# A change to a kernel

A Trainium2 kernel in raw Bass. Each change is traced through the code before it is run; then its result is given, and at the end why.

## The inputs

From the reference program:

~~~python
D_MODEL = 1024
BATCH = 1
SEQ = 512
DEPTH = 1
CHUNK = 64
N_LEFT_CHUNKS = 8
BAND = (N_LEFT_CHUNKS + 1) * CHUNK
A_HEADS = 8
A_HEAD_DIM = 64
A_WIDTH = A_HEADS * A_HEAD_DIM
REL_CLIP = 256
B_HEADS = 8
B_HEAD_DIM = 64
B_WIDTH = B_HEADS * B_HEAD_DIM
IDX_HEADS = 8
IDX_DIM = 32
TOPK_MAX = 256
Q_BLOCK = 128
ROPE_THETA = 500000.0
ROT_DIM_B = B_HEAD_DIM // 4
ROT_DIM_IDX = IDX_DIM // 4
EPS = 1e-6
NEG = -1e30
SPLIT_SIZES = (
    A_WIDTH, A_WIDTH, A_WIDTH, A_WIDTH,
    B_WIDTH, B_HEAD_DIM, B_HEAD_DIM, B_WIDTH,
    IDX_HEADS * IDX_DIM, IDX_DIM, IDX_HEADS,
    D_MODEL, D_MODEL,
)
IN_WIDTH = sum(SPLIT_SIZES)
DEPTH_2 = 2
N_MIXERS = 2
N_A_LAYERS = (DEPTH_2 + 1) // 2
N_B_LAYERS = DEPTH_2 // 2
HG_HEADS = 6
HG_KDIM = 128
HG_VDIM = 128
HG_CHUNK = 64
HG_F = HG_HEADS * HG_KDIM
HG_V = HG_HEADS * HG_VDIM
MLA_HEADS = 6
MLA_Q_LORA = 384
MLA_KV_LORA = 256
MLA_NOPE = 128
MLA_ROPE = 64
MLA_QK = MLA_NOPE + MLA_ROPE
MLA_VDIM = 128
ROPE_THETA_2 = 10000.0
MIX_W = 768
def setup_inputs(seed=0):
    out = dict(first_inputs(seed))
    for name, value in second_inputs(seed + 1).items():
        if name != "x":
            out[name + "_2"] = value
    return out
def setup_inputs(seed=0):
    import zlib
    import numpy as np
    out = dict(_drawn_inputs(seed))
    spreads = {}
    factors = {'norm_gain': 3.452,
     'b_merge': 8.0,
     'rel_bias': 5.569,
     'mix_norm_g_2': 3.402,
     'ffn_norm_g_2': 2.84,
     'mem_norm_g_2': 8.0,
     'mem_q_norm_g_2': 8.0,
     'mem_k_norm_g_2': 8.0,
     'conv_b_2': 2.913,
     'hg_lb_logits_2': 2.902,
     'hg_out_norm_g_2': 4.622,
     'mla_qa_norm_g_2': 8.0,
     'mla_kva_norm_g_2': 8.0,
     'mla_q_norm_g_2': 8.0,
     'mla_k_norm_g_2': 8.0}
    for name, (base, spread) in spreads.items():
        noise = np.random.default_rng([zlib.crc32(name.encode()), seed]).standard_normal(out[name].shape)
        drawn = base * np.exp(spread * noise) if base else spread * noise
        out[name] = __import__('jax').numpy.asarray(drawn.astype(out[name].dtype))
    for name, factor in factors.items():
        out[name] = (out[name] * factor).astype(out[name].dtype)
    return out
~~~

## The kernel

This version passes the check below. Parts that the changes do not touch are left out, as marked.

~~~python
import itertools
from contextlib import ExitStack
import numpy as np
import concourse.bass as bass
from concourse import mybir
F32 = mybir.dt.float32
F32R = mybir.dt.float32r
I32 = mybir.dt.int32
I8 = mybir.dt.int8
ALU = mybir.AluOpType
ACT = mybir.ActivationFunctionType
P = 128
TOK = 512
NT = TOK // P
D = 1024
KD = D // P
# ... lines 17 to 22 left out
DH = 64
NHEAD = 8
# ... lines 25 to 31 left out
RING = 4
SPLIT = 2
# ... lines 34 to 46 left out
        self.slabs, self.banks, self.kts, self.empties = slabs, banks, kts, empties
        self.done = slabs[-1] + 1
# ... lines 49 to 51 left out
    jobs, emptied, place, before, n, u, at_ = {}, [], [], [], 0, 0, 0
# ... lines 53 to 134 left out
JOBS, EMPTIED, PLACE, BEFORE, NSLAB = plan_stream()
NSLAB += SPLIT
HALVED = [1] + list(range(JOBS["mk01"].slabs[0], JOBS["qm00"].slabs[0] + 1)) + [JOBS["wo02"].slabs[0]]
# ... lines 138 to 141 left out
def plan_heads():
    plan, idx, groups = {}, 0, {}
    for group, names, parts, m, nt in (("mk", [f"mk{l}{k}" for l in range(2) for k in range(2)], 1, 2, MEM // P),
# ... lines 145 to 149 left out
        for a, name in enumerate(names):
# ... lines 151 to 157 left out
def spread_of(name):
    return HEADS[name][0] - 2 * (name[:2] in ("ho", "kn"))
def rooted(q):
    return q - (q > 5)
SCALED = [f"{g}{k}" for g in ("ga", "gb", "za", "zb") for k in range(KD if g[0] == "z" else 4)]
# ... lines 163 to 168 stand in the diff
WO0 = [6, 7, 0, 1, 2, 3, 4, 5]
_t1 = 6.28125
_t2 = float(np.round((2 * np.pi - _t1) * 2 ** 20) / 2 ** 20)
TURN = (_t1, _t2, float(2 * np.pi - _t1 - _t2))
HALFTURN = 3.1415925
ROUND = 12582912.0
def build(nc, stream, xt_in, memt_in, pars, convp, consts, rope_tabs, toep, masks8, resets, cz_in, pos_in, out):
    with ExitStack() as ctx:
        BASE = 16512
        KB = 1024
        def at(name, shape, kb, dt=F32):
            return nc.alloc_sbuf_tensor_at(name, shape, dt, offset=BASE + int(kb * KB))
        def bank(name):
            return ctx.enter_context(nc.psum_tensor(name, [P, TOK], F32))
        def sem(name):
            return ctx.enter_context(nc.semaphore(name))
# ... lines 185 to 187 left out
        RAW = at("RAW", [P, RING, SLAB], 48)
        WH = at("WH", [P, SPLIT, SLAB], 64, F32R)
        WL = at("WL", [P, SPLIT, SLAB], 72, F32R)
# ... lines 191 to 207 left out
        A0 = 115
        QA = at("QA", [P, 4, TOK], A0 + 0)
        KA = at("KA", [P, 4, TOK], A0 + 8)
        VA = at("VA", [P, NT, 512], A0 + 16)
        QB = at("QB", [P, 4, TOK], A0 + 24)
# ... lines 213 to 220 left out
        COSB = at("COSB", [P, TOK], A0 + 60)
        SINB = at("SINB", [P, TOK], A0 + 62)
        PT2 = at("PT2", [P, 2, TOK], A0 + 60)
        VB = at("VB", [P, NT, DH], A0 + 64)
        IW = at("IW", [P, NT, IDXH], A0 + 65)
        MB = at("MB", [P, 1152], A0 + 66)
# ... lines 227 to 232 stand in the diff
        YAL = at("YAL", [P, 4, TOK], A0 + 8, F32R)
        YBL = at("YBL", [P, 4, TOK], A0 + 16, F32R)
        YBH = at("YBH", [P, 4, TOK], A0 + 24, F32R)
        MH = at("MH", [P, KD, TOK], A0 + 32, F32R)
        ML = at("ML", [P, KD, TOK], A0 + 48, F32R)
# ... lines 238 to 245 left out
        YH = at("YH", [P, KD, TOK], A0 + 0, F32R)
# ... lines 247 to 283 left out
        QRS = [at(f"QRS{h}", [P, TOK], A0 + kb, F32R) for h, kb in enumerate((38, 40, 42, 84, 86, 70))]
# ... lines 285 to 287 left out
        QMS1 = [at(f"QMS1{p}", [P, 2, TOK], kb, F32R) for p, kb in enumerate((28, 44))]
        MKH1 = at("MKH1", [P, 4, MEM], A0 + 62, F32R)
        MKL1 = at("MKL1", [P, 4, MEM], A0 + 66, F32R)
        YLM = at("YLM", [P, 2, TOK], A0 + 68, F32R)
# ... lines 292 to 294 left out
        HALF = [slice(0, DH), slice(DH, P)]
# ... lines 296 to 310 left out
        def square_at(idx):
            if idx < KN0:
                return SQ[:, idx % 2, :]
            return (SQ[:, 0, :], SQ[:, 1, :], PB[:, 0, :], PB[:, 1, :])[(idx - KN0) % 4]
        GAIN2 = LBC[:, 8:16]
        GAINQK = LBC[:, 1:2]
# ... lines 317 to 322 stand in the diff
            c = COLS[name][0] + i
            return PAR[:, c:c + 1]
        raw_in = [sem(f"raw_in{i}") for i in range(RING)]
        hi_done = sem("hi_done")
        lo_done = sem("lo_done")
        hi_half = sem("hi_half")
# ... lines 329 to 331 left out
        dve_emptied = sem("dve_emptied")
# ... lines 333 to 364 left out
        qn_sum = sem("qn_sum")
        vb_turned = sem("vb_turned")
        acc_done = sem("acc_done")
        xh_done = sem("xh_done")
        xl_done = sem("xl_done")
        kb_high = sem("kb_high")
# ... lines 371 to 376 stand in the diff
        sum_made = sem("sum_made")
        x_back = sem("x_back")
        squared = sem("squared")
        scaled = sem("scaled")
        rot_done = sem("rot_done")
        turn_clear = sem("turn_clear")
        qb_turned = sem("qb_turned")
        roped = sem("roped")
# ... lines 385 to 455 left out
        def flipped(s):
            if s["kind"] == "m0":
                return TB[:, :].rearrange("p (e w) -> p e w", e=2), PT[:, 0, :].rearrange("p (e w) -> p e w", e=2)
            pt = (PT2 if s["kind"] in "ab" else PT3) if s["g"] // 2 % 2 else PT
            return DBS[:, 0:2, 0:s["w"]], pt[:, :, 0:s["w"]]
        def steps_a():
            for p in range(4):
                for i in range(NT):
                    for e in range(2):
# ... lines 465 to 471 stand in the diff
                                   kind="a", grp=p)
        def steps_b():
            for p in range(4):
                for i in range(NT):
                    for e in range(2):
# ... lines 477 to 479 left out
                        q = QS[:, h, P * i:P * i + P]
                        yield dict(qk=[(q, KBH[:, 0:w]), (q, KBL[:, 0:w])], w=w,
                                   bias=CHB if i == 0 else MB[:, off:off + w],
                                   v=[VB[:, s, :] for s in range(i + 1)],
                                   bank=OUT2[p % 2], o=OUT2[p % 2][r, P * i:P * i + P], first=(i == 0 and e == 0), last=(i == NT - 1 and e == 1),
                                   kind="b", grp=p)
        def steps_m(l):
            for p in range(2):
                for i in range(NT):
                    for e in range(2):
# ... lines 490 to 493 left out
                        qk = [(stack[:, P * i:P * i + P], k[:, h, :]) for k in k_parts]
                        yield dict(rq=RQM[:, c:c + 1], both=RQM[:, c - e:c - e + 2], qk=qk, w=MEM,
                                   bias=CZ[:, 0:MEM],
                                   v=[MVT[l][:, s, DH * h:DH * h + DH] for s in range(2)],
                                   bank=MOUT[l][p], o=MOUT[l][p][r, P * i:P * i + P], first=(i == 0 and e == 0), last=(i == NT - 1 and e == 1),
                                   kind=f"m{l}", grp=p)
        def steps_l():
            for j in range(0, MLH, 2):
                for i in range(NT):
                    for e in range(2):
# ... lines 504 to 506 left out
                        yield dict(rq=HR[:, GROUPS["qn"][0] % 2, c, :],
# ... lines 508 to 513 left out
                                   kind="l", grp=h)
# ... lines 515 to 523 left out
        for name, it in (("ab", list(steps_a()) + list(steps_b())), ("m0", list(steps_m(0))),
                         ("lm", list(steps_lm()))):
# ... lines 526 to 543 left out
        def _(sp):
# ... lines 545 to 556 left out
            with sp.Fori(1, NSLAB // RING) as it:
                for j in range(RING):
                    sp.wait_ge(lo_done, it * RING + (j - RING + 1))
                    sp.dma_start(RAW[:, j, :], stream[bass.ds(it * RING + j, 1)].rearrange("o p n -> (o p) n")
                                 ).then_inc(raw_in[j], 16)
            for n in range(NSLAB // RING * RING, NSLAB):
                sp.wait_ge(lo_done, n - RING + 1)
                sp.dma_start(RAW[:, n % RING, :], stream[n]).then_inc(raw_in[n % RING], 16)
            for m in range(KD):
                sp.wait_ge(dve_emptied, EMPTIED[JOBS[f"dn1{m}"].banks[0]][1])
# ... lines 567 to 569 left out
        def _(pool):
            def low(j, n):
                s = j % SPLIT
                pool.wait_ge(hi_done, n + 1)
                nc.gpsimd.tensor_tensor(WL[:, s, :], RAW[:, j, :], WH[:, s, :].bitcast(F32),
                                        ALU.subtract).then_inc(lo_done, 1)
            def lows(first, end):
                a, b = -(-first // RING), end // RING
                for n in range(first, a * RING):
                    low(n % RING, n)
                with pool.Fori(a, b) as it:
                    for j in range(RING):
                        low(j, it * RING + j)
                for n in range(b * RING, end):
                    low(n % RING, n)
            def low_in_halves(n):
                a, b = slice(0, SLAB // 2), slice(SLAB // 2, SLAB)
                pool.wait_ge(hi_half, HALVED.index(n) + 1)
                nc.gpsimd.tensor_tensor(WL[:, n % SPLIT, a], RAW[:, n % RING, a], WH[:, n % SPLIT, a].bitcast(F32),
                                        ALU.subtract).then_inc(lo_half, 1)
                pool.wait_ge(hi_done, n + 1)
                nc.gpsimd.tensor_tensor(WL[:, n % SPLIT, b], RAW[:, n % RING, b], WH[:, n % SPLIT, b].bitcast(F32),
                                        ALU.subtract).then_inc(lo_done, 1)
            s0 = JOBS["hg0"].slabs[0]
# ... lines 594 to 600 stand in the diff
            lows(HALVED[-2] + 1, s0 + 1)
            pool.wait_ge(decays_ready, 1)
            pool.wait_ge(exp_done, segments["m0"][-1][1]["g"] + 1)
            for h in range(HG):
                b = HB[:, h, :]
                for l in range(8):
# ... lines 607 to 609 left out
                    elif h:
                        pool.wait_ge(lv_x, 9 * h - 2 * (l == 0))
                    if l < 7:
# ... lines 613 to 616 left out
                        nc.gpsimd.tensor_tensor(ev[:, :, 1, :], bv[:, :, 1, :], ref, ALU.subtract)
                        nc.gpsimd.tensor_tensor(ev[:, :, 0, :], ref, bv[:, :, 0, :], ALU.subtract).then_inc(lv_e, 1)
                    else:
                        bv = b.rearrange("p (n m) -> p n m", m=P)
                        nc.gpsimd.tensor_tensor(e.rearrange("p (n m) -> p n m", m=P),
                                                bv[:, :, P - 1:P].broadcast_to([P, NT, P]), bv, ALU.subtract).then_inc(lv_e, 1)
                    if h and l == 7:
                        low((s0 + h + 1) % RING, s0 + h + 1)
                    if h == 1 and l == 1:
                        pool.wait_ge(lv_w, 10)
                        low((s0 + 1) % RING, s0 + 1)
            n = JOBS["wo02"].slabs[0]
            low((n - 1) % RING, n - 1)
            low_in_halves(n)
            def rope_key_low(h):
                pool.wait_ge(kr_high, h + 1)
                nc.gpsimd.tensor_tensor(KRL[:, h, :], KRD[:, h, :], KRH[:, h, :].bitcast(F32), ALU.subtract).then_inc(kr_low, 1)
            lows(n + 1, JOBS["uqn0"].slabs[0])
# ... lines 635 to 643 left out
        def _(pe):
            mm = nc.tensor.matmul
            def wait_empty(u):
                if BEFORE[u] is not None:
                    who, c = EMPTIED[BEFORE[u]]
                    pe.wait_ge(act_emptied if who == "act" else dve_emptied, c)
# ... lines 650 to 652 left out
            def feature_tiles(name, hi, lo, n=TOK, xready=None, inputs=None):
# ... lines 654 to 657 left out
                for k in range(job.kts):
                    sl = job.slabs[k // 8]
                    s, c = sl % SPLIT, slice(P * (k % 8), P * (k % 8) + P)
                    if sl in HALVED and k % 8 == 0:
                        pe.wait_ge(lo_half, HALVED.index(sl) + 1)
                    elif k % 8 == 0 or sl in HALVED and k % 8 == 4:
                        pe.wait_ge(lo_done, sl + 1)
                    if xready is not None:
                        pe.wait_ge(xl_done, xready + k + 1)
# ... lines 667 to 677 left out
            def packed_tiles(name, operands, part=None):
# ... lines 679 to 681 left out
                pe.wait_ge(lo_done, sl + 1)
                for a, (hi, lo) in enumerate(operands):
                    wait_empty(job.banks[a])
# ... lines 685 to 699 left out
            def token_tiles(name, hi, lo, n, tiles=NT, xready=None, part=None):
                job = JOBS[name]
                per = job.kts // len(job.slabs)
                for j, sl in enumerate(job.slabs):
                    s = sl % SPLIT
                    for kk in range(per):
                        k = j * per + kk
                        if sl in HALVED and kk == 0:
                            pe.wait_ge(lo_half, HALVED.index(sl) + 1)
                        elif kk == (per // 2 if sl in HALVED else 0):
                            pe.wait_ge(lo_done, sl + 1)
                        if xready is not None:
                            pe.wait_ge(xl_done, xready + k + 1)
                        for t in range(tiles):
                            if k == 0:
                                wait_empty(job.banks[t])
# ... lines 716 to 752 left out
            def attention(seg, banks_read, beside=None, pieces=lambda k: 2 * (k >= 2), third=(), turned=()):
                n, twos, late = len(seg), seg[0][0]["kind"] == "a", seg[0][0]["kind"] == "m1"
                def values_of(pair):
                    pe.wait_ge(pt_done, pair[0]["g"] // 2 + 1)
                    if pair[0]["first"] and pair[1]["left"]:
                        pe.wait_ge(o_out, pair[1]["left"])
                    nv = len(pair[0]["v"])
                    _, pt = flipped(pair[0])
                    for t in range(nv):
                        for e, s in enumerate(pair):
# ... lines 763 to 766 left out
                for k in range(n + 3 + late):
                    if k < n:
                        pair = seg[k]
                        if pair[0]["scored"] and "rq" in pair[0]:
                            pe.wait_ge(score_read, pair[0]["scored"] - SCALED0)
                        elif pair[0]["scored"]:
# ... lines 773 to 778 stand in the diff
                        if pair[0]["kind"] == "m1":
                            pe.wait_ge(mk_low, 4)
                            pe.wait_ge(qm_low, 4)
                        if pair[0]["kind"] == "l" and pair[0]["first"]:
                            pe.wait_ge(kr_low, pair[1]["grp"] + 1)
                            pe.wait_ge(qr_low, pair[1]["grp"] + 1)
                        parts = range(len(pair[0]["qk"]))
                        for a, s in ([(a, s) for s in pair for a in parts] if pair[0]["kind"] == "m1" else itertools.product(parts, pair)):
                            last = mm(s["score"][:, 0:s["w"]], *s["qk"][a], start=(a == 0), stop=(a == len(s["qk"]) - 1))
                            if a == len(s["qk"]) - 1:
# ... lines 789 to 797 left out
                    if 2 <= k < n + 2:
                        pair = seg[k - 2]
                        if pair[0]["g"]:
                            pe.wait_ge(pt_done, pair[0]["g"] // 2)
                        tb, _ = flipped(pair[0])
                        for wait in turned if k == 2 else ():
                            pe.wait_ge(*wait)
                        for e, s in enumerate(pair):
# ... lines 806 to 809 left out
            def rotate(r, mat, src, ready):
                pe.wait_ge(*ready)
                if r >= 2:
                    pe.wait_ge(roped, r - 1 if r < 8 else r)
# ... lines 814 to 868 left out
            pe.wait_ge(roped, 4)
# ... lines 870 to 884 left out
            pe.wait_ge(*emptied("ka3", dve_emptied))
            pe.wait_ge(*emptied("va"))
# ... lines 887 to 984 left out
            first, second = (feature_tiles(f"wo0{k}", lambda j: YH[:, WO0[j], :],
                                           lambda j: YL[:, YLSLOT[WO0[j]], :] if WO0[j] < HG else YLM[:, WO0[j] - HG, :],
                                           inputs=output_ready) for k in range(2))
            def output_spread(a):
                pe.wait_ge(*((ho_out, 4), (ho_out, 5), emptied("hg4", dve_emptied), (lv_cp, 59), (lv_cp, 60), (ho_out, 6))[a])
# ... lines 990 to 995 left out
            for h in range(HG):
                tiles = GATE_AT.get(h, [1, 2, 3, 4, 5, 7, 7, 8])
                for l in range(10):
                    if l:
                        level(h, l)
                    if h and l == 6:
                        if h == 1:
                            pe.wait_ge(*emptied("hg0", dve_emptied))
# ... lines 1004 to 1097 left out
            def turn(k):
# ... lines 1099 to 1103 left out
            pe.wait_ge(*emptied("ckv1", dve_emptied))
# ... lines 1105 to 1113 left out
            pe.wait_ge(*emptied("cq2", dve_emptied))
# ... lines 1115 to 1144 left out
            pe.wait_ge(roped, 12)
# ... lines 1146 to 1158 left out
        def _(act):
            A = nc.scalar.activation
            split_next = [0]
            def high(n, turn=0, turns=0):
                if n >= SPLIT:
                    act.wait_ge(slab_used, turn * turns + (n - SPLIT + 1))
                act.wait_ge(raw_in[n % RING], turn * (16 * turns // RING) + 16 * (n // RING + 1))
                if n in HALVED:
                    A(WH[:, n % SPLIT, 0:SLAB // 2], RAW[:, n % RING, 0:SLAB // 2], ACT.Copy).then_inc(hi_half, 1)
                    A(WH[:, n % SPLIT, SLAB // 2:], RAW[:, n % RING, SLAB // 2:], ACT.Copy).then_inc(hi_done, 1)
                else:
                    A(WH[:, n % SPLIT, :], RAW[:, n % RING, :], ACT.Copy).then_inc(hi_done, 1)
# ... lines 1171 to 1178 left out
            def job_ready(name):
                split_past(name)
                act.wait_ge(slab_used, JOBS[name].done)
# ... lines 1182 to 1199 left out
            def late_tile(k, dk, b, gain, final=None):
# ... lines 1201 to 1207 left out
                A(flat(X[:, dk, :]), DB[b][:, :], ACT.Copy).then_inc(x_back, 1)
# ... lines 1209 to 1225 left out
            def attention(seg, after=None, ending=None, outputs=False):
                n = len(seg)
                def high_out(pair):
                    for s in pair:
                        if s["last"]:
                            act.wait_ge(pv_done, s["g"] // 2 + 1)
                            A(YH1[:, s["grp"] + 6 * (s["kind"] == "m1"), :], s["bank"][:, :], ACT.Copy).then_inc(o_high, 1)
                for k in range(n + 1):
# ... lines 1234 to 1245 left out
                    if k >= 1:
# ... lines 1247 to 1252 left out
                        A(pt, tb, ACT.Copy).then_inc(pt_done, 1)
# ... lines 1254 to 1277 left out
            A(SQ[0:72, 1, :], DB[JOBS["vbiw"].bank()][0:72, :], ACT.Copy).then_inc(act_emptied, 1)
# ... lines 1279 to 1292 left out
            for a in range(P // IDXD):
                A(IK[IDXD * a:IDXD * a + IDXD, :], both[DH:DH + IDXD, :], ACT.Copy)
            for half in HALF:
                last = A(KBT[half, :], both[0:DH, :], ACT.Copy)
# ... lines 1297 to 1300 left out
            for i in range(1, NT):
                w = P * (i + 1)
                for h in range(IDXH):
# ... lines 1304 to 1307 left out
                    n += 1
                    if n in (4, 8):
                        split_past(f"qa{n // 4 + 1}")
                    elif n % 4 == 0:
                        split_past(f"ka{n // 4 - 3}")
            act.wait_ge(roped, 4)
# ... lines 1314 to 1322 stand in the diff
                else:
                    split_past("va")
# ... lines 1325 to 1330 stand in the diff
                for to, at_ in ((DH * h, DH * h + 8), (DH * h + 8, DH * h)):
                    act.dma_start(QBT[to:to + 8, :, :], QB[at_:at_ + 8, :, :]).then_inc(qb_turned, 16)
            def scaled_evac(name, *args, **kw):
                split_past(name)
                act.wait_ge(xscaled, SCALED.index(name) + 1)
                evac(name, *args, **kw)
            def query_high(p):
                act.wait_ge(roped, 5 + p)
                for e, r in enumerate(HALF):
# ... lines 1340 to 1355 stand in the diff
            scaled_evac("za7", ZA[:, 7, :], ACT.Identity, bias=col("bm0", 7))
            act.wait_ge(act_emptied, EMPTIED[JOBS["za7"].banks[0]][1])
            act.wait_ge(pv_done, segments["ab"][-1][0]["g"] // 2 + 1)
            for a in range(2):
                act.dma_start(MRAW[a][:, :, :], memt_in[:, 4 * a:4 * a + 4, :]).then_inc(mem_in, 16)
            act.dma_start(X[:, :, :], xt_in.rearrange("k p n -> p k n")).then_inc(x_again, 16)
# ... lines 1362 to 1390 left out
            def memory_squares(l):
                for k in range(2):
                    act.wait_ge(dve_emptied, EMPTIED[JOBS[f"mk{l}{k}"].banks[0]][1])
# ... lines 1394 to 1408 left out
            act.wait_ge(act_emptied, EMPTIED[JOBS["qm01"].banks[0]][1])
            for k in range(2):
                head_square(HEADS[f"qm0{k}"][1][0], QM[:, k, :])
            for k in range(HG):
# ... lines 1413 to 1420 left out
                if k in (1, 2):
                    A(QMS0[HALF[k - 1], k - 1:4:2, :], QM[HALF[k - 1], :, :], ACT.Copy).then_inc(qm0_high, 1)
                if k in (3, 4):
                    act.wait_ge(hs_done, HEADS["mk01"][0] + 1)
                    for half in (HALF[k - 3], HALF[4 - k]):
                        A(MKH0[half, k - 3:4:2, :], MKT[0][HALF[k - 3], :, :], ACT.Copy).then_inc(mk0_high, 1)
            for k in range(HG):
                if k == 4:
                    split_past("hq0")
                act.wait_ge(act_emptied, EMPTIED[JOBS[f"hf{k}"].banks[0]][1])
# ... lines 1431 to 1439 left out
            def next_slab(s):
# ... lines 1441 to 1445 left out
                if s["g"] % 2 and k == 3:
                    act.wait_ge(slab_used, JOBS["hv0"].done)
# ... lines 1448 to 1456 left out
            act.wait_ge(slab_used, JOBS["hv1"].done)
            values(1, (0, 1))
            act.wait_ge(act_emptied, EMPTIED[JOBS["hv1"].banks[1]][1])
# ... lines 1460 to 1462 left out
            def head_out(h):
                act.wait_ge(ho_mm, h + 1)
                A(HQ[:, h, :], OB[:, :], ACT.Copy).then_inc(ho_out, 1)
# ... lines 1466 to 1472 left out
            def output_high(h, bank_):
                act.wait_ge(out_made, h + 1)
                A(YH[:, h, :], bank_, ACT.Copy).then_inc(yh_made, 1)
# ... lines 1476 to 1513 left out
            def tail(l, ni):
# ... lines 1515 to 1520 left out
                with act.Fori(0, FF // 2) as it:
                    for jj in range(2):
# ... lines 1523 to 1531 left out
                        act.wait_ge(dve_emptied, it * 4 + (EMPTIED[u0 + 2 * jj][1]))
# ... lines 1533 to 1548 left out
            def evacuated(name, t=0):
                act.wait_ge(act_emptied, EMPTIED[JOBS[name].banks[t]][1])
# ... lines 1551 to 1566 left out
            for h in range(3):
                act.wait_ge(ukn_part, h + 1)
                A(KN[:, h, :], DB[JOBS["ukn0"].bank(h)], ACT.Copy).then_inc(act_emptied, 1)
# ... lines 1570 to 1579 left out
            for e, r in enumerate(HALF):
                for half in (r, HALF[1 - e]):
                    A(MKH1[half, e:4:2, :], MKT[1][r, :, :], ACT.Copy).then_inc(mk_high, 1)
            evac("qm11", QM1[:, 1, :])
            evacuated("qm11")
            for p in range(2):
                for e, r in enumerate(HALF):
                    A(QMS1[p][r, e, :], QM1[r, p, :], ACT.Copy).then_inc(qm_high, 1)
# ... lines 1588 to 1625 left out
            def head_values(k):
                act.wait_ge(slab_used, JOBS[f"uv{k}"].done)
# ... lines 1628 to 1643 left out
        def _(dve):
# ... lines 1645 to 1662 left out
            def first_scaled(name):
                dve.wait_ge(slab_used, JOBS[name].done)
                b = DB[JOBS[name].bank()]
                V.tensor_tensor(b, b, ROOT0[:, :], ALU.mult).then_inc(xscaled, 1)
            def first_out(name, dst, scale=1.0):
                dve.wait_ge(slab_used, JOBS[name].done)
                V.scalar_tensor_tensor(dst, DB[JOBS[name].bank()], scale, ROOT0[:, :], ALU.mult, ALU.mult).then_inc(dve_emptied, 1)
# ... lines 1670 to 1676 left out
            def rope(r, x, cos, sin, turned, ready):
                dve.wait_ge(*ready)
                if r:
                    dve.wait_ge(roped, r)
                link(V.tensor_tensor(TMP[:, 0, :], turned, sin, ALU.mult))
                link(V.tensor_tensor(x, x, cos, ALU.mult))
                V.tensor_tensor(x, x, TMP[:, 0, :], ALU.add).then_inc(roped, 1)
            def late_low(k, dk, b, gain, sums=((SC[1], SQ),)):
                dve.wait_ge(x_back, k + 1)
                V.scalar_tensor_tensor(flat(XL[:, dk, :]), DB[b], gain, flat(XH[:, dk, :]).bitcast(F32), ALU.mult, ALU.subtract
                                       ).then_inc(dve_emptied, 1)
# ... lines 1688 to 1709 left out
            def group_out(s):
# ... lines 1711 to 1720 left out
                else:
                    t = p + 6 * (s["kind"] == "m1")
                    dve.wait_ge(o_high, LATENT_OUT[t] - 10)
                    V.tensor_tensor(YL1[:, t, :], src, YH1[:, t, :].bitcast(F32), ALU.subtract).then_inc(o_out, 1)
# ... lines 1725 to 1727 left out
                low = YLM[:, p, :] if s["kind"] == "m0" else lo[:, t, :]
                V.tensor_tensor(low, src, hi[:, t, :].bitcast(F32), ALU.subtract).then_inc(o_out, 1)
                if src is not s["bank"]:
                    dve.wait_ge(o_out, s["group"] + 1)
            def attention(seg, beside=None, keep=False, between=None):
# ... lines 1733 to 1743 left out
                for k in range(n + 4 + late):
# ... lines 1745 to 1748 left out
                    if k < n:
                        for s in seg[k]:
                            g = s["g"]
                            if s["kind"] == "a" and s["first"]:
                                dve.wait_ge(toep_in[s["grp"] % 2], 16 * (1 + s["grp"] // 2))
                            dve.wait_ge(qk_done, seg[k][1]["g"] + 1 if s["kind"] == "m1" else g + 1)
# ... lines 1755 to 1763 left out
                            V.scalar_tensor_tensor(least, least, -1.0, s["both"], ALU.mult, ALU.mult).then_inc(bm_done, 2)
# ... lines 1765 to 1783 left out
            for k in range(KD):
                dve.wait_ge(x_in[k], 16)
                dve.wait_ge(xh_done, k + 1)
                V.scalar_tensor_tensor(XL[:, k, :], X[:, k, :], col("norm_gain", k), XH[:, k, :].bitcast(F32), ALU.mult,
                                       ALU.subtract).then_inc(xl_done, 1)
# ... lines 1789 to 1799 left out
            V.tensor_tensor(LBC[:, 12:18], lg[2], mx, ALU.subtract).then_inc(lb_e, 1)
# ... lines 1801 to 1826 left out
            for i in range(1, NT):
                w = P * (i + 1)
                sc = MB[:, off:off + w]
                for h in range(IDXH):
# ... lines 1831 to 1838 left out
                    if n in (4, 8):
                        first_out(f"qa{n // 4 + 1}", QA[:, n // 4 + 1, :], DH ** -0.5)
                    elif n % 4 == 0:
                        first_out(f"ka{n // 4 - 3}", KA[:, n // 4 - 3, :])
                off += w
            dve.wait_ge(iacc_done, n)
            def selection():
                off = 0
                for i in range(1, NT):
# ... lines 1848 to 1850 left out
                    for _ in range(TOPK // 8):
                        link(V.max(MX8[:, :], sc))
                        link(V.match_replace(sc, MX8[:, :], sc, TAKEN))
                        yield
                    link(V.tensor_scalar(sc, sc, 0.5 * (TAKEN + BARRED), NEG, ALU.is_gt, ALU.mult))
                    off += w
            chosen = selection()
            for _ in range(40):
# ... lines 1859 to 1866 stand in the diff
                if k and k % 4 == 0:
                    first_scaled(f"za{k // 4 - 1}")
# ... lines 1869 to 1878 stand in the diff
            for k in range(KD):
                first_scaled(f"zb{k}")
                j = JOBS[f"pab{k}"]
                dve.wait_ge(slab_used, j.done)
                dve.wait_ge(za_gate, k + 1)
                V.tensor_tensor(TMP[:, 0, :], DB[j.bank()][:, :], ZA[:, k, :], ALU.mult).then_inc(dve_emptied, 1)
                dve.wait_ge(act_emptied, EMPTIED[JOBS[f"zb{k}"].banks[0]][1])
                V.tensor_tensor(TMP[:, 1, :], DB[j.bank(1)][:, :], SQ[:, k % 2, :], ALU.mult).then_inc(dve_emptied, 1)
                dve.wait_ge(dve_emptied, EMPTIED[j.banks[1]][1])
# ... lines 1888 to 1895 left out
            for k in range(KD):
                j = JOBS[f"o1_{k}"]
                dve.wait_ge(slab_used, j.done)
                V.tensor_tensor(DB[j.bank()], DB[j.bank()], X[:, k, :], ALU.add).then_inc(sum_made, 1)
                for a in range(3 * k, min(3 * k + 3, 2 * KD)):
# ... lines 1901 to 1903 left out
                    V.scalar_tensor_tensor(MXL[:, t, c], memory(t), col(f"mem{l}", t), MXH[:, t, c].bitcast(F32), ALU.mult,
                                           ALU.subtract).then_inc(xl_done, 1)
# ... lines 1906 to 1918 left out
            def memory_keys(l):
                for k in range(2):
                    j = JOBS[f"mk{l}{k}"]
                    dve.wait_ge(slab_used, j.done)
                    V.tensor_tensor(MKT[l][:, k, :], DB[j.bank()][:, 0:MEM], ROOTM[:, :], ALU.mult).then_inc(dve_emptied, 1)
# ... lines 1924 to 1945 left out
            def root_scaled(name):
                dve.wait_ge(slab_used, JOBS[name].done)
# ... lines 1948 to 1974 left out
            for e, r in enumerate(HALF):
                dve.wait_ge(qm0_high, e + 1)
                for p in range(2):
                    V.tensor_tensor(QMS0[HALF[1 - e], 2 * p + e, :], QM[r, p, :], QMS0[r, 2 * p + e, :].bitcast(F32),
                                    ALU.subtract).then_inc(qm0_low, 1)
            root_scaled("hf5")
            for e, r in enumerate(HALF):
                dve.wait_ge(mk0_high, 2 * e + 2)
                for half in HALF:
                    V.tensor_tensor(MKL0[half, e:4:2, :], MKT[0][r, :, :], MKH0[r, e:4:2, :].bitcast(F32),
                                    ALU.subtract).then_inc(mk0_low, 1)
# ... lines 1986 to 2000 left out
            def gate(h):
                dve.wait_ge(hg_tanh, h + 1)
                V.scalar_tensor_tensor(HGT[:, h, :], HGT[:, h, :], 1.0, DB[JOBS[f"hg{h}"].bank()], ALU.add, ALU.mult
                                       ).then_inc(dve_emptied, 1)
            def output_made(h, bank_):
                dve.wait_ge(hs_rb, spread_of(f"ho{h}") + 1)
                link(V.scalar_tensor_tensor(bank_, HQ[:, h, :], LBC[:, 0:1], bank_, ALU.mult, ALU.mult))
                dve.wait_ge(dve_emptied, EMPTIED[JOBS[f"hg{h}"].banks[0]][1])
                V.tensor_tensor(bank_, bank_, HGT[:, h, :], ALU.mult).then_inc(out_made, 1)
            def output_gated(h):
                dve.wait_ge(hs_sq, HEADS[f"ho{h}"][1][0] + 1)
                dve.wait_ge(dve_emptied, EMPTIED[JOBS[f"hg{h}"].banks[0]][1])
                link(V.scalar_tensor_tensor(HQ[:, h, :], HQ[:, h, :], LBC[:, 0:1], HGT[:, h, :], ALU.mult, ALU.mult))
            def output_low(h, bank_):
                dve.wait_ge(yh_made, h + 1)
                V.tensor_tensor(YL[:, YLSLOT[h], :], bank_, YH[:, h, :].bitcast(F32), ALU.subtract).then_inc(hs_done, 1)
# ... lines 2017 to 2116 left out
            def tail(l, ni, gain):
# ... lines 2118 to 2132 left out
                with dve.Fori(0, FF // 2) as it:
                    for jj in range(2):
                        pair = it * 2 + (base + jj)
# ... lines 2136 to 2276 left out
def host_layout(inputs):
# ... lines 2278 to 2281 left out
    qa, ka, va, ga, qb, kb, vb, gb, iq, ik, iw, za, zb = (w_in[:, o[i]:o[i + 1]] for i in range(13))
# ... lines 2283 to 2293 left out
    def token(name, w):
        t, slabs = tiles(w), JOBS[name].slabs
# ... lines 2296 to 2370 left out
        for half in range(2):
# ... lines 2372 to 2374 left out
    def rotation(head, rot, sign):
        m, half = np.zeros((P, P), np.float32), rot // 2
# ... lines 2377 to 2386 left out
    def rope_table(head, rot):
        half = rot // 2
# ... lines 2389 to 2408 left out
    return dict(stream=stream, xt=xt, memt=memt, pars=pars, convp=convp, consts=consts, rope=rope_tabs,
                toep=toep, masks8=masks8, resets=resets, cz=cz, pos=f["positions_2"][0].astype(np.int32))
# ... lines 2411 to 2424 left out
~~~

## The check

Each version is built for the chip and then run in the instruction-level simulator with its race detector on. The run must end, and the outputs must be finite and agree with the reference within bounds. A version can fail by a data race, a semaphore race, a deadlock, NaN or inf, wrong values, a read of memory that it has not written, or a refusal by the build. The simulator fills memory that was never written with NaN and refuses most reads of bytes that still belong to an earlier tile.

## Change 1, to the kernel above

~~~diff
--- before.py
+++ after.py
@@ -163,6 +163,7 @@
 SPREAD_AT = [(4, 4), (5, 4), (5, 6)]
 GATE_AT = {0: [1, 2, 4, 5, 7, 7], 5: [0, 1, 1, 2, 2, 3, 4, 5]}
 CROSSED = {(0, 1): 0, (1, 2): 1, (2, 3): 2, (0, 2): 3, (1, 3): 4, (0, 3): 5}
+KEY_ORDER = [0, 2, 1, 3]
 YLSLOT = [0, 6, 2, 3, 4, 5]
 LATENT_OUT = [11, 12, 14, 15, 16, 17, 13, 18]
 WO1 = [0, 1, 6, 2, 3, 4, 5, 7]
@@ -227,6 +228,9 @@
         ZA = at("ZA", [P, KD, TOK], A0 + 71)
         QBT = at("QBT", [P, 4, TOK], A0 + 71)
         QS = at("QS", [P, NHEAD, TOK], 0, F32R)
+        QAL = at("QAL", [P, 4, TOK], A0 + 0, F32R)
+        KAS = [at("KAS0", [P, 4, TOK], A0 + 0, F32R), at("KAS1", [P, 4, TOK], A0 + 79, F32R)]
+        KAL = [at("KAL0", [P, 4, TOK], A0 + 71, F32R), at("KAL1", [P, 4, TOK], A0 + 8, F32R)]
         KBH = at("KBH", [P, TOK], A0 + 56, F32R)
         KBL = at("KBL", [P, TOK], A0 + 90, F32R)
         YAH = at("YAH", [P, 4, TOK], A0 + 0, F32R)
@@ -317,6 +321,10 @@
         GAINM = [LBC[:, 2 + l:3 + l] for l in range(2)]
         def memory(k):
             return MRAW[k // 4][:, k % 4, :]
+        def key_high(p, e):
+            return KAS[p // 2][:, 2 * (p % 2) + e, :]
+        def key_low(p, e):
+            return KAL[p % 2][:, 2 * (p // 2) + e, :]
         def flat(t):
             return t if len(t.shape) == 2 else t.rearrange("p o n -> p (o n)")
         def col(name, i=0):
@@ -371,6 +379,13 @@
         kb_low = sem("kb_low")
         qs_high = sem("qs_high")
         qs_low = sem("qs_low")
+        qa_high = sem("qa_high")
+        qa_low = sem("qa_low")
+        qa_in = sem("qa_in")
+        ka_high = sem("ka_high")
+        ka_in = sem("ka_in")
+        ka_low = sem("ka_low")
+        ka_zero = sem("ka_zero")
         x_again = sem("x_again")
         rscaled = sem("rscaled")
         root_sq = sem("root_sq")
@@ -465,7 +480,8 @@
                         r = slice(DH * e, DH * e + DH)
                         w = P * (i + 1)
                         h = 2 * p + e
-                        yield dict(qk=[(QA[r, p, P * i:P * i + P], KA[r, p, 0:w])], w=w,
+                        q = QS[:, h, P * i:P * i + P]
+                        yield dict(qk=[(q, key_high(p, e)[:, 0:w]), (q, key_low(p, e)[:, 0:w])], w=w,
                                    bias=TP[:, p % 2, e, TOK - w:TOK],
                                    v=[VA[:, s, DH * h:DH * h + DH] for s in range(i + 1)],
                                    bank=OUT2[p % 2], o=OUT2[p % 2][r, P * i:P * i + P], first=(i == 0 and e == 0), last=(i == NT - 1 and e == 1),
@@ -594,7 +610,47 @@
             nc.gpsimd.memset(QBT[:, :, :], 0.0).then_inc(turn_clear, 1)
             low(0, 0)
             low_in_halves(1)
-            lows(2, JOBS["za7"].done + SPLIT)
+            def query_rest(p):
+                for e, r in enumerate(HALF):
+                    pool.wait_ge(qa_high, 2 * p + e + 1)
+                    if e:
+                        pool.wait_ge(qa_low, 2 * p + 1)
+                    nc.gpsimd.tensor_tensor(QAL[r, p, :], QA[r, p, :], QS[r, 2 * p + e, :].bitcast(F32),
+                                            ALU.subtract).then_inc(qa_low, 1)
+            def key_rest(p):
+                turn = 2 * KEY_ORDER.index(p)
+                for e, r in enumerate(HALF):
+                    if e:
+                        pool.wait_ge(ka_low, turn + 1)
+                    nc.gpsimd.tensor_tensor(key_low(p, e)[r, :], KA[r, p, :], key_high(p, e)[r, :].bitcast(F32),
+                                            ALU.subtract).then_inc(ka_low, 1)
+                pool.wait_ge(ka_low, turn + 2)
+                for e in range(2):
+                    if e:
+                        pool.wait_ge(ka_zero, turn + 1)
+                    nc.gpsimd.memset(key_low(p, e)[HALF[1 - e], :].bitcast(F32), 0.0).then_inc(ka_zero, 1)
+                pool.wait_ge(ka_zero, turn + 2)
+            n = JOBS["va"].slabs[0] + 1
+            lows(2, n)
+            for p in range(4):
+                low((n + p) % RING, n + p)
+                pool.wait_ge(lo_done, n + p + 1)
+                query_rest(p)
+                pool.wait_ge(qa_low, 2 * p + 2)
+            m = JOBS["gb3"].slabs[0]
+            lows(n + 4, m)
+            pool.wait_ge(roped, 8)
+            pool.wait_ge(ka_high, 8)
+            pool.wait_ge(lo_done, m)
+            key_rest(KEY_ORDER[0])
+            low(m % RING, m)
+            pool.wait_ge(lo_done, m + 1)
+            key_rest(KEY_ORDER[1])
+            low((m + 1) % RING, m + 1)
+            pool.wait_ge(lo_done, m + 2)
+            for p in KEY_ORDER[2:]:
+                key_rest(p)
+            lows(m + 2, JOBS["za7"].done + SPLIT)
             lows(JOBS["za7"].done + SPLIT, HALVED[1])
             for n in HALVED[1:-1]:
                 low_in_halves(n)
@@ -773,6 +829,11 @@
                             pe.wait_ge(bm_done, pair[0]["scored"])
                         for wait in third if k == 2 else ():
                             pe.wait_ge(*wait)
+                        if pair[0]["kind"] == "a" and pair[0]["first"]:
+                            if k == 0:
+                                pe.wait_ge(qa_in, 32)
+                                pe.wait_ge(ka_in, 64)
+                            pe.wait_ge(ka_zero, 2 * KEY_ORDER.index(pair[0]["grp"]) + 2)
                         if pair[0]["kind"] == "b" and pair[0]["first"]:
                             pe.wait_ge(kb_low, 1)
                             pe.wait_ge(qs_low, 2 * pair[0]["grp"] + 2)
@@ -1314,9 +1375,32 @@
             for p in range(2):
                 act.dma_start(TP[:, p, :, :], toep[p]).then_inc(toep_in[p], 16)
             A(KBH[:, :], KBT[:, :], ACT.Copy).then_inc(kb_high, 1)
+            def first_query_high(p):
+                act.wait_ge(dve_emptied, EMPTIED[JOBS[f"qa{p}"].banks[0]][1])
+                for e, r in enumerate(HALF):
+                    A(QS[r, 2 * p + e, :], QA[r, p, :], ACT.Copy).then_inc(qa_high, 1)
+            def first_key_high(p):
+                act.wait_ge(dve_emptied, EMPTIED[JOBS[f"ka{p}"].banks[0]][1])
+                for e, r in enumerate(HALF):
+                    A(key_high(p, e)[r, :], KA[r, p, :], ACT.Copy).then_inc(ka_high, 1)
+            def first_keys_across(half):
+                act.wait_ge(ka_high, 8 - 4 * half)
+                for e, r in enumerate(HALF):
+                    act.dma_start(KAS[half][HALF[1 - e], e:4:2, :].bitcast(F32), KAS[half][r, e:4:2, :].bitcast(F32)
+                                  ).then_inc(ka_in, 16)
+            act.wait_ge(xl_done, KD)
+            first_query_high(0)
+            first_query_high(1)
             while split_next[0] < JOBS["va"].done + SPLIT - 1:
                 high(split_next[0])
                 split_next[0] += 1
+                if split_next[0] == JOBS["va"].done - 1:
+                    first_query_high(2)
+                    first_query_high(3)
+                elif split_next[0] == JOBS["va"].done:
+                    first_key_high(2)
+                    first_key_high(3)
+                    first_keys_across(1)
             for t in range(NT):
                 if t < NT - 1:
                     act.wait_ge(va_part, t + 1)
@@ -1325,6 +1409,16 @@
                 A(VA[:, t, :], DB[JOBS["va"].bank(t)][:, :], ACT.Identity, scale=NR[:, t, :]).then_inc(act_emptied, 1)
             for k in range(4):
                 evac(f"qb{k}", QB[:, k, :], scale=DH ** -0.5)
+                if k == 0:
+                    act.wait_ge(qa_low, 8)
+                    for e, r in enumerate(HALF):
+                        act.dma_start(QS[HALF[1 - e], e:NHEAD:2, :].bitcast(F32), QAL[r, :, :].bitcast(F32)
+                                      ).then_inc(qa_in, 16)
+                if k == 2:
+                    act.wait_ge(qa_in, 32)
+                    first_key_high(0)
+                    first_key_high(1)
+                    first_keys_across(0)
             act.wait_ge(turn_clear, 1)
             act.wait_ge(act_emptied, EMPTIED[JOBS["qb3"].banks[0]][1])
             for h in range(P // DH):
@@ -1340,16 +1434,14 @@
                     A(QS[r, 2 * p + e, :], QB[r, p, :], ACT.Copy).then_inc(qs_high, 1)
             for k in range(4):
                 scaled_evac(f"ga{k}", GA[:, k, :], ACT.Silu)
-                if k == 3:
-                    query_high(0)
             for k in range(4):
                 scaled_evac(f"gb{k}", GB[:, k, :], ACT.Silu)
-                if k < 3:
-                    query_high(k + 1)
             def next_bias(s):
                 done, at_ = divmod(s["g"] // 2 - 5, 4)
                 if s is segments["ab"][s["g"] // 2][0] and at_ == 0 and done >= 0:
                     scaled_evac(f"za{done}", ZA[:, done, :], ACT.Identity, bias=col("bm0", done))
+                if s["kind"] == "a" and s["last"]:
+                    query_high(s["grp"])
                 if s["kind"] == "a" and s["last"] and s["grp"] < 2:
                     act.dma_start(TP[:, s["grp"], :, :], toep[s["grp"] + 2]).then_inc(toep_in[s["grp"]], 16)
             attention(segments["ab"], next_bias)
@@ -1859,8 +1951,8 @@
                 next(chosen)
             for k in range(8):
                 first_scaled(SCALED[k])
-                if 2 <= k < 6:
-                    rope(2 + k, QB[:, k - 2, :], COSB[:, :], SINB[:, :], QBT[:, k - 2, :], (qb_turned, 16 * 4))
+                if 1 <= k < 5:
+                    rope(3 + k, QB[:, k - 1, :], COSB[:, :], SINB[:, :], QBT[:, k - 1, :], (qb_turned, 16 * 4))
                 for _ in range(3 if k < 2 else KD if k == 6 else 0):
                     next(chosen, None)
             def gates_scaled(k):
@@ -1869,10 +1961,11 @@
                 if k == 0:
                     dve.wait_ge(kb_high, 1)
                     V.tensor_tensor(KBL[:, :], KBT[:, :], KBH[:, :].bitcast(F32), ALU.subtract).then_inc(kb_low, 1)
-                if 1 <= k <= NHEAD:
-                    p, e = divmod(k - 1, 2)
-                    dve.wait_ge(qs_high, k)
-                    V.tensor_tensor(QS[HALF[1 - e], k - 1, :], QB[HALF[e], p, :], QS[HALF[e], k - 1, :].bitcast(F32),
+                p, e = k // 4 - 1, k % 4 - 1
+                if 0 <= p < 4 and 0 <= e < 2:
+                    h = 2 * p + e
+                    dve.wait_ge(qs_high, h + 1)
+                    V.tensor_tensor(QS[HALF[1 - e], h, :], QB[HALF[e], p, :], QS[HALF[e], h, :].bitcast(F32),
                                     ALU.subtract).then_inc(qs_low, 1)
             attention(segments["ab"], between=gates_scaled)
             dve.wait_ge(o_out, 8)
~~~

### Trace

1. The hunks, in order.
- `KEY_ORDER = [0, 2, 1, 3]`.
- New views: QAL (A0+0..8), KAS0 (A0+0..8), KAS1 (A0+79..87), KAL0 (A0+71..79), KAL1 (A0+8..16).
- Helpers `key_high` and `key_low`, and seven new semaphores.
- `steps_a` scores become two matmuls, with QS stacks against high and low keys.
- Pool gains `query_rest` and `key_rest` between slab lows.
- PE gains waits on qa_in, ka_in and ka_zero.
- Activation gains high copies and the DMAs across halves, and `query_high` moves into `next_bias`.
- DVE ropes move from k 2..5 to k 1..4, and the QS low writes move to other k.

2. Is the algebra right? QS[r, 2p+e] holds the query high part, and the other half gets QAL[r] by DMA, `QS[HALF[1 - e], e:NHEAD:2]`: slots e, e+2, e+4, e+6, which is 2p+e for p = 0..3. Key high sits in both halves, key low in r with zeros opposite. The sum is (qh+ql)·kh + qh·kl. It drops only ql·kl, so the values hold.

3. Who writes every half of KAS? For p=3, e=1: KAS1 slot 3, half 1 by ACT, half 0 by `KAS[half][HALF[1 - e], e:4:2]`, slots 1 and 3. All eight blocks are filled. `ka_high` is 4 after p=2,3, so half=1 waits 8-4=4; half=0 waits 8. ka_in totals 4·16=64 and qa_in 2·16=32. Each is waited only at its full total, which the Trainium skill (DMA page) requires for landed data.

4. Is QA overwritten early? `query_rest` writes QAL in place, half e after qa_high 2p+e+1, so the ACT read is complete. ACT then waits qa_low 8, DMAs QAL out, waits qa_in 32 at k==2 and only then writes KAS0 over it. This alias closes.

5. KAL1 over KA. `key_low(1,0)` is KAL1 slot 0 = KA[:,0], and `key_low(1,1)` is slot 1 = KA[:,1]. Order 0, 2, 1, 3: `key_rest(0)` ends on ka_low 2 and ka_zero 2, then p=2 on 4 and 4. Then p=1 writes slot 0 half 0 from KA[half 0, 1], writes slot 1 half 1 in place, waits ka_low 6, and only then zeroes KA[half 0, 1]. p=3 does the same in slots 2 and 3. ACT reads of KA are closed by `ka_high, 8`. PE waits 2, 6, 4, 8 for groups 0, 1, 2, 3, which matches.

6. KAL0 over QBT. `pool.wait_ge(roped, 8)`: ropes are 3+k for k=1..4, numbers 4..7, and the last brings roped to 8. QBT is then dead.

7. Could that wait hang? Pool has lowered every slab below m = gb3. Rope 7 comes at DVE k=4, after `first_scaled("gb0")`, whose slab is under m if the slabs keep the SCALED order. The qb_turned wait needs ACT past qb3, before ga0. No cycle appears.

8. The va window. Let va start at v with four slabs (a SLAB of 1024 floats, 8·512 columns). Pool lowers v, then v+1, rest 0, v+2, rest 1, v+3, rest 2, v+4, rest 3. ACT copies queries 2 and 3 when split_next is v+3, after high(v+2), which waits slab_used v+1. high(v+3) needs v+2 slabs used, so low v+1; high(v+4) needs low v+2. Pool reaches each before it blocks. `qa_low, 8` at qb0 needs only high(v+4), already issued.

9. QS at 0..16 KiB is filled earlier than before. `act.wait_ge(xl_done, KD)` closes DVE reads of whatever XL is made from; the placements of X and the indexer temporaries are left out, as is what earlier held A0+79..87. Those lines decide nothing here that can be read.

10. ZA over KAL0 and KAS1. za0 is written at pair 5 into slot 0, whose group 0 scores end at pair 3. za1 comes at pair 9. za2 comes at pair 13 into slot 2, `key_low(2,0)`, last read at pair 11, and za3 at 17. za4 comes at pair 21 into KAS1. Scores reach ACT through DVE, so the order is carried.

11. QS reuse. `query_high(p)` follows the last exp of pair 4p+3, whose second step's final matmul is the last reader of the group's slots. DVE writes the other half at k = 5,6; 9,10; 13,14; 17,18, waiting qs_high h+1. At k=5 it needs ACT after pair 3, which asks nothing of DVE at k=5. PE needs qs_low 2 at pair 16 and 8 at pair 28, both issued earlier. YBH over QB is first written after pair 19, later than k=18.

12. Outputs of kind a. YAH slot p overlays KAS0 slot p: group 0 on `key_high(0,0)`, group 1 on `key_high(0,1)`, group 2 on `key_high(1,0)`, group 3 on `key_high(1,1)`, all dead. YAL slot 0 overlays `key_low(1,0)`, still read by pairs 4..7, and slot 2 overlays `key_low(3,0)`, read by 12..15. When does DVE write slot 0?

13. The DVE loop is `range(n + 4 + late)`, which suggests group output for pair k-4, so group 0 at k=7. In that trip the printed `if k < n` block waits `qk_done` for both steps of pair 7, the last pair that reads `key_low(1,0)`. If the output follows that block, the write is ordered; likewise group 2 at k=15 after pair 15. The group output call is in left-out lines, either 1745 to 1748 or 1765 to 1783, so this stays the thinnest margin. If the write itself came first in that trip, it would race.

14. Operands. The DMAs use equal F32 bitcasts with partitions in dim 0. Pool touches only SBUF, with inputs and outputs on the same halves. ACT shifts no partitions in the new copies. The zeros are memset through F32.

15. Weighing: semaphore totals, aliases and slab progress close. The riskiest new access is the YAL write over live `key_low` slots, held by the `qk_done` wait of pairs 7 and 15. The forecast is a pass, with a data race there as the main alternative.

Verdict before the run: it passes the check (chance of passing: 66 in 100).

### Result

The version passed the check. It also gave the right result on a Trainium2 chip.

## Why change 1 passed

A near version failed with a data race:

~~~text
RaceCondition: Serialization hazard (Pool instruction with Q7 core 4 reading SBUF partitions 64-79 then Pool instruction with Q7 core 0 reading SBUF partitions 64-79): the earlier instruction is Pool instruction #21 and engine Pool is only synchronized with Pool instructions through #19 when the current instruction issues; two Q7 cores both reading, or both writing, the same 16 SBUF partitions at the same time can corrupt data and hang the Pool engine (seen on trn2 hardware). Make the Pool engine wait for the earlier instruction's completion before it issues the current one.
Earlier instruction:
[cut]
~~~

From that version to this one:

~~~diff
--- before.py
+++ after.py
@@ -614,26 +614,39 @@
                 for e, r in enumerate(HALF):
                     pool.wait_ge(qa_high, 2 * p + e + 1)
+                    if e:
+                        pool.wait_ge(qa_low, 2 * p + 1)
                     nc.gpsimd.tensor_tensor(QAL[r, p, :], QA[r, p, :], QS[r, 2 * p + e, :].bitcast(F32),
                                             ALU.subtract).then_inc(qa_low, 1)
             def key_rest(p):
+                turn = 2 * KEY_ORDER.index(p)
                 for e, r in enumerate(HALF):
+                    if e:
+                        pool.wait_ge(ka_low, turn + 1)
                     nc.gpsimd.tensor_tensor(key_low(p, e)[r, :], KA[r, p, :], key_high(p, e)[r, :].bitcast(F32),
                                             ALU.subtract).then_inc(ka_low, 1)
-                pool.wait_ge(ka_low, 2 * KEY_ORDER.index(p) + 2)
+                pool.wait_ge(ka_low, turn + 2)
                 for e in range(2):
+                    if e:
+                        pool.wait_ge(ka_zero, turn + 1)
                     nc.gpsimd.memset(key_low(p, e)[HALF[1 - e], :].bitcast(F32), 0.0).then_inc(ka_zero, 1)
+                pool.wait_ge(ka_zero, turn + 2)
             n = JOBS["va"].slabs[0] + 1
             lows(2, n)
             for p in range(4):
                 low((n + p) % RING, n + p)
+                pool.wait_ge(lo_done, n + p + 1)
                 query_rest(p)
+                pool.wait_ge(qa_low, 2 * p + 2)
             m = JOBS["gb3"].slabs[0]
             lows(n + 4, m)
             pool.wait_ge(roped, 8)
             pool.wait_ge(ka_high, 8)
+            pool.wait_ge(lo_done, m)
             key_rest(KEY_ORDER[0])
             low(m % RING, m)
+            pool.wait_ge(lo_done, m + 1)
             key_rest(KEY_ORDER[1])
             low((m + 1) % RING, m + 1)
+            pool.wait_ge(lo_done, m + 2)
             for p in KEY_ORDER[2:]:
                 key_rest(p)
~~~

The easiest break is Pool ordering against itself. `low` spans partitions 0 to 127, so its core 4 reads 64-79. The `e = 1` instruction of `query_rest` or `key_rest` starts at partition 64, so its core 0 reads 64-79.

The GPSIMD page says consecutive Pool instructions are no barrier between Q7 cores. The message extends this to two reads: Pool must wait for the earlier completion. That rule decides the case.

In the near run the earlier instruction, #21, reads 64-79 with core 4, so it is full width. The `e = 0` instruction stops at 63. The pair is likely `low((n + p) % RING, n + p)` and the `e = 1` subtraction of the first `query_rest`. Pool was synchronized only through #19, and `qa_high` counts Activation's work, not Pool's.

Now `pool.wait_ge(lo_done, n + p + 1)` stands between them, and `pool.wait_ge(qa_low, 2 * p + 2)` guards the way back to the next `low`. The key side has `lo_done` at `m`, `m + 1` and `m + 2`, `ka_low` at `turn + 1` and `turn + 2`, and `ka_zero` at `turn + 1` and `turn + 2`. Dropping any single wait was not run.

Before the change, the printed Pool lows here all started at partition 0, so each partition kept its core.

The trace in hindsight. The forecast was right, but the trace never asked which Q7 core serves which partitions. Step 14 checked only memory and matching halves; step 5 used the Pool waits for the KA alias alone. Steps 3 to 6, 8, 10 and 11 recount correctly: `ka_in` 64, `qa_in` 32, `roped` 8, PE's `ka_zero` 2, 6, 4, 8.

Steps 9 and 13 rested on left-out lines, and step 7 assumed the slab order. The simulator pass settles for that run the doubts about the YAL write and the `roped` wait; the chip run shows a right result.

To carry over. When a change adds Pool instructions that start at partition 64 beside full-width ones, map each instruction's Q7 cores from its start partition, and look for a wait on Pool's own completion semaphore wherever two cores touch the same 16 partitions, reads included.
